# A change to a kernel

A Trainium2 kernel in raw Bass. Each change is traced through the code before it is run; then its result is given, and at the end why.

## The inputs

From the reference program:

~~~python
D_MODEL = 1024
BATCH = 1
SEQ = 256
DEPTH = 1
MEM_LEN = 256
MLA_NOPE = 128
MLA_ROPE = 64
MLA_V = 128
MLA_HEADS = D_MODEL // MLA_V
MLA_KV_RANK = 256
GLA_HEADS = 4
GLA_DK = D_MODEL // 2 // GLA_HEADS
GLA_DV = D_MODEL // GLA_HEADS
GLA_GATE_RANK = 16
GLA_GATE_NORMALIZER = 16.0
GLA_CHUNK = 64
MEM_HEADS = 4
MEM_DQK = 64
MEM_DV = D_MODEL // MEM_HEADS
N_BRANCHES = 3
D_FF = 4 * D_MODEL
ATTN_BLOCK = 128
ROPE_THETA = 10000.0
EPS = 1e-6
IN_SPLITS = (
    MLA_HEADS * (MLA_NOPE + MLA_ROPE),
    MLA_KV_RANK,
    MLA_ROPE,
    GLA_HEADS * GLA_DK,
    GLA_HEADS * GLA_DK,
    GLA_HEADS * GLA_DV,
    GLA_GATE_RANK,
    GLA_HEADS * GLA_DV,
    MEM_HEADS * MEM_DQK,
    N_BRANCHES * D_MODEL,
)
D_IN = sum(IN_SPLITS)
GRID_W = 64
CTX_LEN = 256
HEAD_DIM = 64
A_HEADS = 8
A_KV_HEADS = 2
A_GROUPS = A_HEADS // A_KV_HEADS
B_HEADS = 8
B_KV_HEADS = 2
B_GROUPS = B_HEADS // B_KV_HEADS
WINDOW = 128
BLOCK = 128
D_FF_2 = 2816
CONV_WIDTH = 3
LN_EPS = 1e-5
N_MOD = 6
def setup_inputs(seed=0):
    out = dict(first_inputs(seed))
    for name, value in second_inputs(seed + 1).items():
        if name != "x":
            out[name + "_2"] = value
    return out
def setup_inputs(seed=0):
    import zlib
    import numpy as np
    out = dict(_drawn_inputs(seed))
    spreads = {}
    factors = {'g_mix': 4.041,
     'b_gate': 8.0,
     'g_ckv': 8.0,
     'g_q_nope': 8.0,
     'g_k_nope': 8.0,
     'g_q_rope': 8.0,
     'g_k_rope': 8.0,
     'b_gla_gate': 8.0,
     'g_gla_out': 8.0,
     'g_mem': 8.0,
     'g_q_mem': 8.0,
     'g_k_mem': 8.0,
     'g_ffn': 3.334,
     'ctx_2': 8.0,
     'c_ctx_2': 6.141,
     'b_mod_2': 5.738,
     'b_in_2': 8.0,
     'attn_sink_2': 8.0,
     'q_norm_g_2': 8.0,
     'k_norm_g_2': 8.0,
     'w_branch_b_2': 2.958,
     'ln1_b_2': 2.876,
     'conv_b_2': 8.0,
     'ln2_b_2': 2.85}
    for name, (base, spread) in spreads.items():
        noise = np.random.default_rng([zlib.crc32(name.encode()), seed]).standard_normal(out[name].shape)
        drawn = base * np.exp(spread * noise) if base else spread * noise
        out[name] = jnp.asarray(drawn.astype(out[name].dtype))
    for name, factor in factors.items():
        out[name] = (out[name] * factor).astype(out[name].dtype)
    return out
~~~

## The kernel

This version passes the check below. Parts that the changes do not touch are left out, as marked.

~~~python
from contextlib import ExitStack
import numpy as np
import concourse.bass as bass
import concourse.mybir as mybir
F32 = mybir.dt.float32
F32R = mybir.dt.float32r
I32 = mybir.dt.int32
I8 = mybir.dt.int8
ALU = mybir.AluOpType
ACT = mybir.ActivationFunctionType
AX = mybir.AxisListType
P = 128
D = 1024
SEQ = 256
T = SEQ // P
KT = D // P
NEG = -1e30
EPS = 1e-6
H_MLA, NOPE, ROPE, V_MLA, KV_RANK = 8, 128, 64, 128, 256
H_GLA, DK_GLA, DV_GLA, GATE_RANK = 4, 128, 256, 16
H_MEM, DQ_MEM, DV_MEM = 4, 64, 256
# ... lines 22 to 24 left out
COL = {}
for _name, _w in WIDTHS.items():
    COL[_name] = sum(WIDTHS[n] for n in list(WIDTHS)[:list(WIDTHS).index(_name)])
HEADS, KVH, HD = 8, 2, 64
GROUP = HEADS // KVH
# ... lines 30 to 34 left out
RING = 4
UNIT = 2
COLS = 512
AHEAD = 3
class Order:
    def __init__(self, eng, sem):
        self.eng, self.sem, self.n, self.i, self.per = eng, sem, 0, None, 0
    def done(self, ins):
        self.n += 1
        ins.then_inc(self.sem, 1)
        self.eng.wait_ge(self.sem, self.n if self.i is None else self.n + self.per * self.i)
    def enter(self, i, per):
        self.i, self.per, self.n0 = i, per, self.n
# ... lines 48 to 69 left out
        self.no, self.unit, self.landed, self.cols = {}, {}, [], []
# ... lines 71 to 77 left out
        self.units = len(self.landed)
    def bank(self, name):
        return self.no[name] % 2, self.no[name] // 2
PLAN = Plan()
# ... lines 82 to 89 stand in the diff
MOD_LOOP = 3
# ... lines 91 to 93 left out
MLA_PAIRS, AB_PAIRS = H_MLA // 2, HEADS * T
AB_FILL = ["IN3", "IN4", "IN5", "IN6", "BA0", "BA1"]
AB_LAST = 2
def mla_units(j):
    return (1, 3, 4, 6, 8)[min(j, MLA_PAIRS)]
def ab_units(j):
# ... lines 100 to 106 stand in the diff
    out = ["vec.0"] + g("me", 4) + ["vec.1", "vec.2", "vec.3"] + g("h", 4) + ["aT", "z.0", "z.1", "mqT", "mkT", "ck"]
    out += attention_t("MEM", H_MEM)
    out += g("gqT", 2) + g("gkT", 2) + mod(0, 4) + g("go", 4)
    out += ["qn.0", "qn.1", "qn.2", "qn.3", "qr.0", "qr.1", "kp"] + g("kn", 4)
# ... lines 111 to 120 stand in the diff
    out = []
# ... lines 122 to 128 left out
def pairs_t(name, n, extra={}):
    out = []
    for p in range(n):
        out += [f"{name}.PT{2 * p}", f"{name}.PT{2 * p + 1}", f"{name}.O{p}"] + extra.get(p, [])
    return out
T_USE = uses(t_names())
S_USE = uses([f"MEM.{i}" for i in range(H_MEM)] + ["gla.0.0", "gla.0.1", "gla.off"]
# ... lines 136 to 150 left out
def hybrid_kernel(nc, a, out):
    ctx = ExitStack()
    with ctx:
        def sem(name):
            return ctx.enter_context(nc.semaphore(name))
        def sb(name, shape, dt=F32, room=None):
            room = base if room is None else room
            v = nc.alloc_sbuf_tensor_at(name, shape, dt, offset=room.at)
            room.take(int(np.prod(shape[1:])) * (1 if dt is I8 else 4))
            return v
        base = Room(16512)
        acc = [ctx.enter_context(nc.psum_tensor(f"acc{i}", [P, T, COLS], F32)) for i in range(2)]
        tb = [ctx.enter_context(nc.psum_tensor(f"turned{i}", [P, COLS], F32)) for i in range(2)]
# ... lines 164 to 168 left out
        lta = [sb(f"lta_{n}", [P, KT, SEQ], F32R) for n in ("hi", "lo")]
        ident = sb("ident", [P, P])
# ... lines 171 to 177 left out
        x3c = sb("x3c", [P, 16])
# ... lines 179 to 182 left out
        bias = sb("bias", [P, 2, COLS])
        wm = sb("wm", [P, KT // UNIT, UNIT, COLS])
        modrow = sb("modrow", [STRIP_ROWS, COLS])
        turn = sb("turn", [P, 2, COLS])
        prob = sb("prob", [P, 2, COLS])
        probT = sb("probT", [P, 2, COLS])
        work = sb("work", [P, T, D])
        stat = sb("stat", [P, 8, 16])
        soft = sb("soft", [P, 4, 10])
# ... lines 192 to 218 left out
        o_mla = ar(4096, T, D)
# ... lines 220 to 242 left out
        room = ar(4096, T * H_MLA, NOPE)
# ... lines 244 to 248 left out
        ltb = [sb(f"ltb_{n}", [P, KT, SEQ], F32R, shared) for n in ("hi", "lo")]
        last = shared.here()
        kvx = sb("kvx", [P, T, COLS], F32, shared)
# ... lines 252 to 257 left out
        three = later.here()
        qkv = sb("qkv", [P, T, 1536], F32, three)
        qT = [sb(f"qT_{b}", [P, HEADS // 2, SEQ], F32, three) for b in "ab"]
# ... lines 261 to 267 stand in the diff
        actT = [sb(f"act_{n}", [P, FT2, SEQ], F32R, four) for n in ("hi", "lo")]
        upv = [prob, probT]
        conv = [sb("conv", [P, 4, SEQ], F32, four)[:], work[:, 0].rearrange("p (j s) -> p j s", j=4)]
        sig = sb("sig", [P, 2, SEQ], F32, last)
        tap = sb("tap", [P, 4, 4], F32, last)
        landed = [sem(f"weights_landed{i}") for i in range(RING)]
        hi_ready, split_ready, unit_used = sem("hi_ready"), sem("split_ready"), sem("unit_used")
        panel_out = [sem(f"panel_out{i}") for i in range(2)]
        t_full = [sem(f"turned_full{i}") for i in range(2)]
        t_free = [sem(f"turned_free{i}") for i in range(2)]
        s_full = [sem(f"scores_full{i}") for i in range(2)]
        s_free = [sem(f"scores_free{i}") for i in range(2)]
        lt_hi, lt_ready = sem("stationary_hi"), sem("stationary_ready")
        soft_ready = sem("maxima_ready")
        mod_landed = [sem(f"mod_landed{i}") for i in range(KT // UNIT)]
# ... lines 283 to 292 left out
        def ev(name):
            if name not in once:
                once[name] = sem(name)
            return once[name]
# ... lines 297 to 312 left out
        def keys(eng, done, br):
            k0, x0 = 768 * br + 512, 256 * br
            for t in range(T):
                turned_keys = heads(work[:, t, 512:640], KVH)
                rope_2d(eng, done, turned_keys, heads(qkv[:, t, k0:k0 + 128], KVH), KVH, t, work[:, t, 640:1024])
                for j, src in enumerate((turned_keys, heads(kvx[:, t, x0:x0 + 128], KVH))):
                    done(eng.tensor_copy(kdup[:, j, t, :].rearrange("p (h e c) -> p h e c", e=2, c=HD),
                                         src.unsqueeze(2).broadcast_to([P, KVH, 2, HD])))
            eng.sem_inc(ev(("kA_normed", "kB_normed")[br]), 1)
        def queries(eng, done, br, t):
# ... lines 323 to 329 stand in the diff
                    (heads(kvx[:, t, 256:384], KVH), stat[:, 3, 4 + 2 * t:6 + 2 * t], "k_norm_g_2",
                     heads(qT[1][:, 2 + t, 0:128], KVH)))
        BIASED = ["G20", "G21", "G10", "G11", "G00", "G01", "CX"] + [f"IN{c}" for c in range(7)]
        STEPS = {"MEM": (0, H_MEM), "MLA": (H_MEM, H_MLA), "AB": (H_MEM + H_MLA, 2 * HEADS * T)}
        n_gate = {n: i for i, n in enumerate(BIASED)}
        def lt_done(name, g=3):
            return 4 * LT_ORDER.index(name) + g + 1
        block = ctx.enter_context(nc.Block())
        def rows(w, k):
            return w[k * UNIT * P:(k + 1) * UNIT * P, :].rearrange("(k p) n -> p k n", p=P)
        def loads_of(name, k):
            w, w2 = a["w_in"], a["w_in_2"]
            kind, c = name.rstrip("0123456789"), int("".join(ch for ch in name if ch.isdigit()) or 0)
            if kind == "MK":
                first, n = [(0, 256), (256, COLS), (256 + COLS, COLS)][c]
# ... lines 345 to 453 left out
        def _(pool):
# ... lines 455 to 522 left out
            pool.sem_inc(ev("rope_turned"), 1)
# ... lines 524 to 527 left out
            for t in range(T):
                for v, _, _, square in normed(t):
                    order.done(pool.tensor_tensor(square, v, v, ALU.mult))
                pool.sem_inc(ev("ab_sq"), 1)
            pool.wait_ge(ev("ab_inverse"), 1)
            for t in range(T):
                for v, s, gain, _ in normed(t):
# ... lines 535 to 541 stand in the diff
                queries(pool, order.done, 1, t)
            pool.sem_inc(ev("qB_normed"), 1)
            pool.sem_inc(conv_free, 2)
            def conv_product(c, i=None):
# ... lines 546 to 552 left out
                pool.tensor_tensor(lo, cv[:, 2:4], hi.bitcast(F32), ALU.subtract).then_inc(conv_mul, 1)
                pool.wait_ge(conv_mul, c + 1 + 2 * d)
                pool.sem_inc(conv_free, 1)
# ... lines 556 to 560 left out
            conv_product(10)
# ... lines 562 to 568 stand in the diff
                last = k == units_of(name) - 1
                if k == 0 and 0 in tokens:
                    pe.wait_ge(panel_out[s], cnt + 1 + dc)
                if 0 in tokens:
                    pe.wait_ge(split_ready, RING + u + 1 + du)
                for t in tokens:
                    for kk in range(UNIT):
                        tok = slice(t * P, (t + 1) * P)
                        pairs = [(1, whi), (0, whi), (0, wlo)]
                        for j, (part, w) in enumerate(pairs):
                            ins = pe.matmul(acc[s][:, t, 0:n], lhs[part][:, kt0 + kk, tok], w[:, u % RING, kk, 0:n],
                                            start=(k == 0 and kk == 0 and j == 0),
# ... lines 581 to 593 stand in the diff
                        lt_wait(new, k)
                    unit(name, k, lhs, n)
            def t_begin(name):
                b, k = T_USE[name]
                pe.wait_ge(t_free[b], k + 1)
                return tb[b], t_full[b]
            def turn_tokens(name, src, kts=KT, ready=None, per=2, groups=None, after=0):
                for g in groups or range(kts // 2):
                    if ready and g % per == 0:
                        pe.wait_ge(ev(ready), after + g // per + 1)
# ... lines 604 to 614 left out
            def attend(name, n, scores, blocks, values, fill_a=None, fill_b=None, after=None):
# ... lines 616 to 619 left out
                for i in range(n + 1):
                    if i + 1 < n:
                        score(i + 1)
                    if i < n:
# ... lines 624 to 626 left out
                        pe.wait_ge(s_free[b], k + 2)
# ... lines 628 to 634 left out
                    if i >= 1:
                        b, k = T_USE[f"{name}.PT{i - 1}"]
                        pe.wait_ge(t_free[b], k + 2)
                        bank, full = t_begin(f"{name}.O{i - 1}")
# ... lines 639 to 651 stand in the diff
                        b, k = S_USE[f"{name}.{i}"]
                        pe.wait_ge(s_free[b], k + 2)
                        bank, full = t_begin(f"{name}.PT{i}")
                        for j in range(blocks):
                            ins = pe.transpose(bank[:, P * j:P * j + P], prob[:, e, P * j:P * j + P], ident[:])
                        ins.then_inc(full, 1)
                    if p + 1 < n:
                        score(p + 1)
                    fill_units(p + 1)
                    for e in range(2):
                        b, k = T_USE[f"{name}.PT{2 * p + e}"]
# ... lines 663 to 668 stand in the diff
                bank, full = t_begin(f"mod.{c}")
# ... lines 670 to 672 left out
                for k in range(KT // UNIT):
                    pe.wait_ge(mod_landed[k], 16 * (c + 1))
                    for kk in range(UNIT):
                        kt = UNIT * k + kk
# ... lines 677 to 679 left out
                    ins.then_inc(mod_free if kt < KT - 1 else full, 1)
# ... lines 681 to 688 left out
            def lt_wait(name, g=3):
                pe.wait_ge(lt_ready, lt_done(name, g))
# ... lines 691 to 911 left out
            for c in range(2):
                for k in range(D_FF // P // UNIT):
# ... lines 914 to 925 left out
                    if c == 0 and k % 2 == 0:
                        for g in range(2):
                            b, n = T_USE[f"WU{k // 2}.{g}"]
                            pe.wait_ge(t_free[b], n + 2)
                    unit(f"WD{c}", k, ff)
            for k in range(4):
                if k == 1:
                    p, n = PLAN.bank("WD1")
                    pe.wait_ge(panel_out[p], n + 2)
                    turn_tokens("x2", x, groups=(2, 3))
# ... lines 936 to 955 stand in the diff
                            c = P * (2 * g + j)
                            ins = pe.transpose(bank[:, 256 * j + P * t:256 * j + P * t + P],
                                               work[:, t, c:c + P], ident[:])
                    ins.then_inc(full, 1)
            def turned(*names):
                for g in names:
# ... lines 962 to 970 stand in the diff
                return p // (HEADS // 2 * T), p % (HEADS // 2 * T) // T, p % T
            def ab_scores(p, banks):
                br, hp, t = ab_pair(p)
                if p == AB_PAIRS // 2:
                    turned("kB.0", "kB.1", "qB.0", "qB.1")
                return [pe.matmul(banks[e][:, :], qT[br][64 * e:64 * e + 64, hp, P * t:P * t + P],
                                  kT[br][64 * e:64 * e + 64, 2 * hp // GROUP, :], start=True, stop=True)
# ... lines 978 to 1035 stand in the diff
            for k in range(4):
                if k == 2:
                    turn_tokens("ym", ym, ready="ym_ready", per=1, groups=(2, 3))
                lt_wait("ym", k)
# ... lines 1040 to 1047 left out
                    ins.then_inc(full, 1)
            for t in range(T):
# ... lines 1050 to 1056 stand in the diff
                    turn_x3(1)
                lt_wait("x3", k // 2)
                unit("UP0", k, ltb, tokens=(0,))
            for k in range(RING):
                lt_wait("x3", 2 + k // 2)
                unit("UP0", k, ltb, tokens=(1,))
            def conv_turn(c, i=None):
                s, k = PLAN.bank(f"UP{c}")
                pe.wait_ge(panel_out[s], k + 2 + (i if i is not None else 0))
                for g in range(2):
                    b, k = T_USE[f"UP{c}.{g}"]
                    pe.wait_ge(t_free[b], k + 1 + (2 * i if i is not None else 0))
# ... lines 1069 to 1087 left out
        def last_unit(name):
            return PLAN.unit[name] + units_of(name) - 1
        @block.scalar
        def _(act):
# ... lines 1092 to 1100 left out
            def ahead(pos):
                while cursor[0] < min(pos + AHEAD, PLAN.units):
                    split(cursor[0])
                    cursor[0] += 1
# ... lines 1105 to 1111 left out
            def lt_act(name, lt, groups=range(4), before=None):
                for g in groups:
                    if before:
                        before(g)
                    b, k = T_USE[f"{name}.{g}"]
                    act.wait_ge(t_free[b], k + 2)
                    act.copy(lt[0][:, 2 * g:2 * g + 2, :].rearrange("p a b -> p (a b)"), turn[:, g % 2])\
                        .then_inc(lt_hi, 1)
# ... lines 1120 to 1144 left out
            def attend_pairs(name, n, exps, first, units, blocks, between=None, after=None):
                def exp(p):
                    for e in range(2):
                        i = 2 * p + e
                        g = STEPS[name][0] + i
                        b, _ = S_USE[f"{name}.{i}"]
                        act.wait_ge(soft_ready, g + 1)
                        exps(i, e, g % 4, sc[b]).then_inc(s_free[b], 1)
                ahead(first)
                exp(0)
                for p in range(n):
                    ahead(first + units(p))
                    if p >= 1:
                        b, k = T_USE[f"{name}.O{p - 1}"]
                        act.wait_ge(t_full[b], k + 1)
                    for e in range(2):
                        t_out(f"{name}.PT{2 * p + e}", probT[:, e, 0:P * blocks], P * blocks)
                    if between:
                        between(p)
                    if p + 1 < n:
                        exp(p + 1)
                    else:
                        ahead(first + units(n))
                    if after:
                        after(p)
# ... lines 1170 to 1346 left out
            u0 = PLAN.unit["WU1"]
# ... lines 1348 to 1362 left out
            ahead(PLAN.unit["IN0"] - 1)
# ... lines 1364 to 1370 stand in the diff
                ahead(last_unit(name) + 1)
                act.wait_ge(panel_out[s], k + 2)
                act.activation(gate2[:, :, c:c + COLS], gate2[:, :, c:c + COLS], ACT.Sigmoid).then_inc(gate_sig, 1)
# ... lines 1374 to 1376 left out
            def keys_out(br):
                for g in range(KVH):
                    t_out(f"{('kA', 'kB')[br]}.{g}", kT[br][:, g, :])
# ... lines 1380 to 1387 stand in the diff
                    act.activation(soft[:, row, 6:7], GAIN["attn_sink_2"][:, h:h + 1], ACT.Exp,
                                   bias=soft[:, row, 2:3], scale=-1.0)
                return act.activation(prob[:, slot, :], bank[:], ACT.Exp, bias=soft[:, row, 2:3],
                                      scale=HD ** -0.5, accum_out=soft[:, row, 4:5])
            def ab_between(i):
                if i == 1:
                    sqrt("ab", stat[:, 2:4, :])
            def ab_after(i):
                if i == AB_KEYS:
# ... lines 1397 to 1410 stand in the diff
            def root(name, t):
                act.wait_ge(ev(f"{name}_var"), t + 1)
                v = stat[:, 1, 3 + 2 * t:4 + 2 * t]
                act.activation(v, v, ACT.Sqrt).then_inc(ev(f"{name}_std"), 1)
# ... lines 1415 to 1428 stand in the diff
            act.activation(stat[:, 0, 8:9], one_col[:], ACT.Sqrt)
            u0 = PLAN.unit["UP0"] - AHEAD
            ahead(u0 + 1)
# ... lines 1432 to 1479 left out
        def _(dve):
# ... lines 1481 to 1494 left out
            def ahead(pos):
                while cursor[0] < min(pos + AHEAD, PLAN.units):
                    split(cursor[0])
                    cursor[0] += 1
# ... lines 1499 to 1589 left out
            def attend(name, n, maxima, sums, weigh, at_scores, at_turn, after=None):
                def softmax(i):
# ... lines 1592 to 1595 left out
                    maxima(i, soft[:, g % 4], sc[b]).then_inc(soft_ready, 1)
                softmax(0)
                for i in range(n + 1):
                    if i + 1 < n:
                        softmax(i + 1)
                    if i >= 1:
                        b, k = S_USE[f"{name}.{i - 1}"]
                        dve.wait_ge(s_free[b], k + 2)
                        sums(i - 1, soft[:, (STEPS[name][0] + i - 1) % 4])
                    ahead(at_turn(i))
                    if i >= 1:
                        b, k = T_USE[f"{name}.O{i - 1}"]
                        dve.wait_ge(t_full[b], k + 1)
# ... lines 1609 to 1615 stand in the diff
                    for e in range(2):
# ... lines 1617 to 1637 stand in the diff
                b, k = T_USE[f"vec.{g}"]
                dve.wait_ge(t_full[b], k + 1)
                if g < 2:
                    first, n = ((0, 8), (8, 88))[g]
# ... lines 1642 to 1647 left out
                dve.sem_inc(t_free[b], 1)
# ... lines 1649 to 1758 left out
            ins.then_inc(t_free[b], 1)
            dve.wait_ge(t_free[b], k + 2)
            dve.sem_inc(ev("ck_turned"), 1)
# ... lines 1762 to 1768 left out
            def mem_maxima(i, s, bank):
                done(dve.tensor_reduce(s[:, 0:2], bank[:].rearrange("p (t k) -> p t k", t=T), AX.X, ALU.max))
# ... lines 1771 to 1776 stand in the diff
                if 1 <= i < 3:
# ... lines 1778 to 1785 left out
                    if i == 1:
                        dve.wait_ge(ev("c_sig"), 1)
                        done(dve.tensor_tensor(sic[:], sic[:], vcol[:, ROWS["c_2"][0]:ROWS["c_2"][0] + 16], ALU.mult))
                        dve.sem_inc(ev("sic_ready"), 1)
# ... lines 1790 to 1910 left out
            def mla_after(p):
# ... lines 1912 to 1918 left out
            def mix(c):
                part = slice(COLS * c, COLS * c + COLS)
                b, k = T_USE[f"MLA.O{MLA_PAIRS // 2 * (c + 1) - 1}"]
                dve.wait_ge(t_free[b], k + 2)
# ... lines 1923 to 1932 stand in the diff
            for c in range(2):
                name, part = f"WO{c}", slice(COLS * c, COLS * c + COLS)
                p = panel_wait(name)
                frees(name, dve.tensor_tensor(x[:, :, part], x[:, :, part], p[:], ALU.add))
                dve.sem_inc(ev("x1_ready"), 1)
# ... lines 1938 to 2019 left out
            def ab_step(i):
                return i // (HEADS * T), 2 * (i % (HEADS * T) // (2 * T)) + i % 2, i // 2 % T
            def ab_maxima(i, s, bank):
                br, h, t = ab_step(i)
# ... lines 2024 to 2027 left out
                if br == 0:
# ... lines 2029 to 2042 stand in the diff
                        dve.wait_ge(ev("ab_sq"), t + 1)
                        norm_sums(t)
                    var(stat[:, 2:4, :], HD).then_inc(ev("ab_var"), 1)
                elif i == 1:
                    inverse("ab", stat[:, 2:4, :])
                    dve.sem_inc(ev("ab_inverse"), 1)
                elif i == 2:
                    done(dve.scalar_tensor_tensor(x3c[:, 0:8], modc[:, 32:40], 1.0, ln1c[:, 0:8], ALU.add, ALU.mult))
                    done(dve.scalar_tensor_tensor(x3c[:, 8:16], modc[:, 32:40], 1.0, ln1c[:, 8:16], ALU.add, ALU.mult))
# ... lines 2052 to 2064 stand in the diff
                dve.wait_ge(gate_sig, 6 + 2 * br + 2)
                g = gate2[:, :, D * br + COLS * c:D * br + COLS * c + COLS]
                if br == 0:
                    frees(name, dve.tensor_tensor(ym[:, :, part], p[:], g, ALU.mult))
                else:
                    for e in range(2):
                        half = slice(256 * e, 256 * e + 256)
                        ins = dve.tensor_tensor(g[:, :, half], p[:, :, half], g[:, :, half], ALU.mult)
                        done(ins) if e == 0 else frees(name, ins)
# ... lines 2074 to 2081 stand in the diff
                lt_dve("ym", lta, groups=(2 * c, 2 * c + 1))
            def residual(src, g, t):
                part = slice(COLS * g, COLS * g + COLS)
                p = acc[PLAN.bank(f"{src}{g}")[0]]
                ins = dve.tensor_tensor(work[:, t, part], p[:, t], gate_row[:, part], ALU.mult)
                if t == T - 1:
                    frees(f"{src}{g}", ins)
                else:
                    done(ins)
                done(dve.scalar_tensor_tensor(x[:, t, part], x[:, t, part], ALPHA, work[:, t, part], ALU.mult, ALU.add))
# ... lines 2092 to 2095 left out
            def spread_of(name, t):
                v = stat[:, 1, 3 + 2 * t:4 + 2 * t]
                done(dve.bn_aggr(stat[:, 1, 2 + 2 * t:4 + 2 * t], stat[:, 4 + t, 0:12]))
                dve.tensor_scalar(v, v, 1.0, LN_EPS, ALU.mult, ALU.add).then_inc(ev(f"{name}_var"), 1)
# ... lines 2100 to 2104 left out
            def first_half(gate, src):
                panel_wait(f"{src}0")
# ... lines 2107 to 2116 stand in the diff
                for half in (slice(0, COLS), slice(COLS, D)):
                    dve.tensor_scalar(x[:, t, half], x[:, t, half], mean_of(t), v, ALU.subtract, ALU.mult)\
                       .then_inc(ev("x3_ready"), 1)
            def x3_low(t, g):
                n = 2 * t + g
                dve.wait_ge(lt_hi, lt_done("x3", n))
                part = slice(P * t, P * t + P)
                dve.tensor_tensor(ltb[1][:, 4 * g:4 * g + 4, part], turn[:, n % 2].rearrange("p (j s) -> p j s", j=4),
                                  ltb[0][:, 4 * g:4 * g + 4, part].bitcast(F32), ALU.subtract).then_inc(lt_ready, 1)
# ... lines 2126 to 2130 left out
            u0 = PLAN.unit["UP0"] - AHEAD
            ahead(u0 + 2)
# ... lines 2133 to 2145 stand in the diff
                dve.tensor_copy(tap[:].rearrange("p v (g f) -> p v g f", g=2), v).then_inc(ev("tap_ready"), 1)
            def conv_taps(c, i=None):
                d, cv = i if i is not None else 0, conv[c % 2]
                for pair in range(2):
# ... lines 2150 to 2157 left out
                    dve.sem_inc(t_free[b], 1)
                dve.sem_inc(ev("conv_sums"), 1)
            ahead(PLAN.unit["UP1"])
            u0 = PLAN.unit["UP1"]
# ... lines 2162 to 2176 left out
            for t in range(T):
# ... lines 2178 to 2184 stand in the diff
            for t in range(T):
# ... lines 2186 to 2188 left out
                else:
                    dve.wait_ge(unit_used, RING + last_unit("DN1") + 1)
# ... lines 2191 to 2222 left out
~~~

## The check

Each version is built for the chip and then run in the instruction-level simulator with its race detector on. The run must end, and the outputs must be finite and agree with the reference within bounds. A version can fail by a data race, a semaphore race, a deadlock, NaN or inf, wrong values, a read of memory that it has not written, or a refusal by the build. The simulator fills memory that was never written with NaN and refuses most reads of bytes that still belong to an earlier tile.

## Change 1, to the kernel above

~~~diff
--- before.py
+++ after.py
@@ -82,8 +82,9 @@
 def uses(names, banks=2):
     return {n: (i % banks, i // banks) for i, n in enumerate(names)}
 GATE_COLS = {"gate1": (16, ("mod.4", "mod.5")), "gate2": (40, ("mod.10", "mod.11"))}
-AB_KEYS, AB_QUERIES, AB_OUT = 5, 6, 8
-AB_GATE = 1
+AB_KEYS, AB_QUERIES = 5, 6
+AB_SPAN = 4
+AB_GATE = 4
 MOD_CTX = 4
 STRIPS = 4
 STRIP_ROWS = 32 * (STRIPS - 1) + 2
@@ -100,7 +101,7 @@
     return min((4 * KT + 2 * KT // 2) // UNIT - AB_LAST, j + 2)
 def units_done(units, total):
     return next(p for p in range(AB_PAIRS) if units(p + 1) >= total)
-IN_DONE, BA_DONE = [units_done(ab_units, 4 * c) for c in (1, 2, 3, 4)], AB_PAIRS - 1
+IN_DONE = [units_done(ab_units, 4 * c) + 1 for c in (1, 2, 3, 4)]
 def t_names():
     g = lambda n, k: [f"{n}.{i}" for i in range(k)]
     mod = lambda first, n: [f"{v}.{c}" for c in range(first, first + n) for v in ("mod", "modt")]
@@ -111,10 +112,9 @@
     out += pairs_t("MLA", MLA_PAIRS)
     out += g("y", 4) + g("hc", 4) + g("h2", 4)
     out += [f"WU{c}.{i}" for c in range(8) for i in range(2)] + g("mod", 12)[MOD_CTX:]
-    out += g("x2", 4) + g("kA", 2) + g("qA", 2)
-    out += pairs_t("AB", AB_PAIRS, {AB_GATE: g("gate1", 2), AB_KEYS: g("kB", 2), AB_QUERIES: g("qB", 2),
-                                    AB_OUT: g("oab", 4)[:2]})
-    out += g("oab", 4)[2:] + g("ym", 4) + g("x3", 4)[:2] + g("gate2", 2) + g("x3", 4)[2:]
+    out += g("x2", 4) + g("qA", 2) + g("kA", 2)
+    out += pairs_t("AB", AB_PAIRS, {AB_GATE: g("gate1", 2), AB_KEYS: g("kB", 2), AB_QUERIES: g("qB", 2)})
+    out += g("ym", 4) + g("x3", 4)[:2] + g("gate2", 2) + g("x3", 4)[2:]
     out += [f"UP{c}.{i}" for c in range(11) for i in range(2)]
     return out
 def attention_t(name, n, extra={}):
@@ -261,7 +261,8 @@
         kT = [sb(f"kT_{b}", [P, KVH, 2 * SEQ], F32, three) for b in "ab"]
         kdup = sb("kdup", [P, 2, T, KVH * 2 * HD], F32, three)
         gate2 = sb("gate2", [P, T, 2 * D], F32, three)
-        oab = sb("oab", [P, T, D], F32, three)
+        oabT = sb("oabT", [P, KT, SEQ], F32, three)
+        inverse_row = sb("inverse_row", [P, P], F32, three)
         ym = work
         four = later.here()
         lnrow = sb("lnrow", [P, 2, D], F32, four)
@@ -323,7 +324,7 @@
             src = heads(qkv[:, t, 768 * br:768 * br + 512], HEADS)
             rope_2d(eng, done, heads(work[:, t, 0:512], HEADS), src, HEADS, t, work[:, t, 640:1024])
         def normed(t):
-            room = oab[:, t, 512:1024]
+            room = oabT[:, 4 * t + 2:4 * t + 4, :].rearrange("p a b -> p (a b)")
             return ((heads(qkv[:, t, 768:1280], HEADS), stat[:, 2, 8 * t:8 * t + 8], "q_norm_g_2", heads(room, HEADS)),
                     (heads(qkv[:, t, 1280:1408], KVH), stat[:, 3, 2 * t:2 * t + 2], "k_norm_g_2",
                      heads(qT[1][:, t, 0:128], KVH)),
@@ -535,7 +536,7 @@
                     order.done(pool.tensor_tensor(v, v, s.unsqueeze(2).broadcast_to([P, v.shape[1], HD]), ALU.mult))
                     order.done(pool.tensor_tensor(v, v, GAIN[gain].unsqueeze(1).broadcast_to([P, v.shape[1], HD]), ALU.mult))
             pool.wait_ge(ev("qA_normed"), 1)
-            b, k = T_USE["qA.1"]
+            b, k = T_USE["kA.1"]
             pool.wait_ge(t_full[b], k + 1)
             keys(pool, order.done, 1)
             for t in range(T):
@@ -562,7 +563,7 @@
         @block.tensor
         def _(pe):
             pe.sem_inc(unit_used, RING)
-            def unit(name, k, lhs, n=COLS, first_kt=None, i=None, per=0, tokens=range(T)):
+            def unit(name, k, lhs, n=COLS, first_kt=None, i=None, per=0, tokens=range(T), announce=False):
                 u, (s, cnt) = PLAN.unit[name] + k, PLAN.bank(name)
                 du, dc = (per * i, per // 8 * i) if i is not None else (0, 0)
                 kt0 = UNIT * k if first_kt is None else first_kt
@@ -581,13 +582,13 @@
                                             stop=(last and kk == UNIT - 1 and j == 2))
                 if T - 1 in tokens:
                     ins.then_inc(unit_used, 1)
-                elif last and name in ("OUT1", "DN1"):
+                elif announce:
                     ins.then_inc(ev(f"{name}_first_tokens"), 1)
             def tokens_in_turn(name, lhs):
                 n = units_of(name)
                 for t in range(T):
                     for k in range(n - RING, n):
-                        unit(name, k, lhs, tokens=(t,))
+                        unit(name, k, lhs, tokens=(t,), announce=(t == 0 and k == n - 1))
             def panel(name, lhs, n=COLS, new=None):
                 for k in range(units_of(name)):
                     if new:
@@ -639,13 +640,15 @@
                         values(i - 1, bank, probT[:, (STEPS[name][0] + i - 1) % 2, :]).then_inc(full, 1)
                     if after:
                         after(i)
-            def attend_pairs(name, n, scores, blocks, values, fill_units, after=None):
+            def attend_pairs(name, n, scores, blocks, values, fill_units, after=None, fill_rest=None):
                 def score(p):
                     banks = [s_begin(f"{name}.{2 * p + e}") for e in range(2)]
                     for ins, (_, full) in zip(scores(p, [bank for bank, _ in banks]), banks):
                         ins.then_inc(full, 1)
                 score(0)
                 fill_units(0)
+                if fill_rest:
+                    fill_rest(0)
                 for p in range(n):
                     for e in range(2):
                         i = 2 * p + e
@@ -663,6 +666,8 @@
                         pe.wait_ge(t_free[b], k + 2)
                     bank, full = t_begin(f"{name}.O{p}")
                     values(p, bank).then_inc(full, 1)
+                    if fill_rest:
+                        fill_rest(p + 1)
                     if after:
                         after(p)
             def mod_panel(c):
@@ -936,20 +941,20 @@
                 lt_wait("x2", k)
                 unit("IN0", k, lta)
             panel("IN1", lta)
-            def turn_keys(br):
+            def turn_keys(br, groups=range(KVH)):
                 name = ("kA", "kB")[br]
                 pe.wait_ge(ev(f"{name}_normed"), 1)
-                for g in range(KVH):
+                for g in groups:
                     bank, full = t_begin(f"{name}.{g}")
                     for j in range(2):
                         for t in range(T):
                             ins = pe.transpose(bank[:, 256 * j + P * t:256 * j + P * t + P],
                                                kdup[:, j, t, P * g:P * g + P], ident[:])
                     ins.then_inc(full, 1)
-            def turn_queries(br):
+            def turn_queries(br, groups=range(2)):
                 name = ("qA", "qB")[br]
                 pe.wait_ge(ev(f"{name}_normed"), 1)
-                for g in range(2):
+                for g in groups:
                     bank, full = t_begin(f"{name}.{g}")
                     for j in range(2):
                         for t in range(T):
@@ -962,9 +967,10 @@
                     b, k = T_USE[g]
                     pe.wait_ge(t_free[b], k + 2)
             for k in range(4):
-                if k == 3:
+                if k == 1:
+                    turn_queries(0)
+                elif k == 3:
                     turn_keys(0)
-                    turn_queries(0)
                 unit("IN2", k, lta)
             turned("kA.0", "kA.1", "qA.0", "qA.1")
             def ab_pair(p):
@@ -978,58 +984,56 @@
                         for e in range(2)]
             def ab_values(p, bank):
                 br, hp, t = ab_pair(p)
+                group = HD * (2 * hp // GROUP)
+                for kt in range(4):
+                    v = qkv[:, kt, 768 * br + 640:768 * br + 768] if kt < 2 else \
+                        kvx[:, kt - 2, 256 * br + 128:256 * br + 256]
+                    for e in range(2):
+                        pe.matmul(bank[HD * e:HD * e + HD, 0:P], v[:, group:group + HD],
+                                  probT[:, e, P * kt:P * kt + P], start=(kt == 0), stop=(kt == 3))
+                pe.wait_ge(ev("ab_sums"), p + 1)
                 for e in range(2):
-                    for kt in range(4):
-                        v = qkv[:, kt, 768 * br + 640:768 * br + 768] if kt < 2 else \
-                            kvx[:, kt - 2, 256 * br + 128:256 * br + 256]
-                        ins = pe.matmul(bank[:, HD * e:HD * e + HD], probT[:, e, P * kt:P * kt + P],
-                                        v[:, HD * (2 * hp // GROUP):][:, 0:HD], start=(kt == 0), stop=(kt == 3))
+                    ins = pe.matmul(bank[HD * e:HD * e + HD, P:2 * P],
+                                       soft[:, (2 * p + e) % 4, 8:9].broadcast_to([P, HD]), ident[:],
+                                    start=True, stop=True)
                 return ins
-            def ab_unit(j):
+            def ab_unit(j, tokens=range(T)):
                 if j < 16:
-                    unit(AB_FILL[j // 4], j % 4, lta)
+                    unit(AB_FILL[j // 4], j % 4, lta, tokens=tokens)
                     return
-                if j == 16:
+                if j == 16 and 0 in tokens:
                     lt_wait("oab", 1)
-                unit(AB_FILL[4 + (j - 16) // 2], j % 2, ltb, first_kt=2 * (j % 2))
-            def ab_fill(p):
+                unit(AB_FILL[4 + (j - 16) // 2], j % 2, ltb, first_kt=2 * (j % 2), tokens=tokens)
+            def ab_fill(p, tokens):
                 for j in range(ab_units(p - 1) if p else 0, ab_units(p)):
-                    ab_unit(j)
-            def turn_out(first, last):
-                for g in range(first, last):
-                    bank, full = t_begin(f"oab.{g}")
-                    for kk in range(2):
-                        for t in range(T):
-                            c = P * (2 * g + kk)
-                            ins = pe.transpose(bank[:, 256 * kk + P * t:256 * kk + P * t + P], oab[:, t, c:c + P], ident[:])
-                    ins.then_inc(full, 1)
-            def gate_rows(name):
+                    ab_unit(j, tokens)
+            def gate_rows(name, groups=range(2)):
                 first, made = GATE_COLS[name]
                 turned(*made)
-                for g in range(2):
+                for g in groups:
                     bank, full = t_begin(f"{name}.{g}")
                     for j in range(4):
                         c = first + 4 * g + j
                         ins = pe.transpose(bank[:, P * j:P * j + P], modc[:, c:c + 1].broadcast_to([P, P]), ident[:])
                     ins.then_inc(full, 1)
-            def ab_between(i):
+            def ab_turn(i, g):
                 if i == AB_GATE:
-                    gate_rows("gate1")
+                    gate_rows("gate1", (g,))
                 elif i == AB_KEYS:
-                    turn_keys(1)
+                    turn_keys(1, (g,))
                 elif i == AB_QUERIES:
-                    turn_queries(1)
-                elif i == AB_OUT:
-                    turned(f"AB.O{AB_PAIRS // 2 - 1}")
-                    turn_out(0, 2)
-            attend_pairs("AB", AB_PAIRS, ab_scores, 4, ab_values, ab_fill, after=ab_between)
+                    turn_queries(1, (g,))
+            def ab_rest(p):
+                if p > 0:
+                    ab_turn(p - 1, 0)
+                ab_fill(p, (1,))
+            attend_pairs("AB", AB_PAIRS, ab_scores, 4, ab_values, lambda p: ab_fill(p, (0,)), after=lambda p: ab_turn(p, 1),
+                         fill_rest=ab_rest)
             ab_unit(18)
-            turned(f"AB.O{AB_PAIRS - 1}")
-            turn_out(2, 4)
             ab_unit(19)
-            lt_wait("oab")
             for name in ("BB0", "BB1"):
                 for k in range(2):
+                    lt_wait("oab", 2 + k)
                     if name == "BB1" and k == 1:
                         turn_tokens("ym", ym, ready="ym_ready", per=1, groups=(0, 1))
                     unit(name, k, ltb, first_kt=4 + 2 * k)
@@ -1050,7 +1054,7 @@
                 for k in range(RING):
                     if t == T - 1 and k == RING - 1:
                         turn_x3(0)
-                    unit("OUT1", k, lta, tokens=(t,))
+                    unit("OUT1", k, lta, tokens=(t,), announce=(t == 0 and k == RING - 1))
             for k in range(RING):
                 if k == RING - 1:
                     gate_rows("gate2")
@@ -1364,7 +1368,6 @@
             lt_act("x2", lta, (0, 1))
             ahead(PLAN.unit["IN0"] + 1)
             lt_act("x2", lta, (2, 3))
-            ahead(PLAN.unit["IN3"])
             def gate2_sigmoid(n):
                 name, c = f"IN{3 + n}", COLS * n
                 s, k = PLAN.bank(name)
@@ -1380,8 +1383,10 @@
             def queries_out(br):
                 for g in range(2):
                     t_out(f"{('qA', 'qB')[br]}.{g}", qT[br][:, 2 * g:2 * g + 2, :].rearrange("p a b -> p (a b)"))
+            ahead(PLAN.unit["IN2"] + 1)
+            queries_out(0)
+            ahead(PLAN.unit["IN3"])
             keys_out(0)
-            queries_out(0)
             def ab_exps(i, slot, row, bank):
                 br, h = i // (HEADS * T), 2 * (i % (HEADS * T) // (2 * T)) + i % 2
                 if br == 0:
@@ -1397,14 +1402,18 @@
                     keys_out(1)
                 elif i == AB_QUERIES:
                     queries_out(1)
-                elif i == AB_OUT:
-                    lt_act("oab", ltb, (0, 1))
                 elif i == AB_GATE:
                     gate_row_out("gate1")
+                if i % AB_SPAN == 0 and i > 0:
+                    oab_hi(i // AB_SPAN - 1)
                 if i in IN_DONE:
                     gate2_sigmoid(IN_DONE.index(i))
+            def oab_hi(g):
+                b, k = T_USE[f"AB.O{AB_SPAN * (g + 1) - 1}"]
+                act.wait_ge(t_free[b], k + 2)
+                act.copy(ltb[0][:, 2 * g:2 * g + 2, :], oabT[:, 2 * g:2 * g + 2, :]).then_inc(lt_hi, 1)
             attend_pairs("AB", AB_PAIRS, ab_exps, PLAN.unit["IN3"], ab_units, 4, ab_between, ab_after)
-            lt_act("oab", ltb, (2, 3))
+            oab_hi(3)
             ahead(PLAN.unit["OUT0"])
             lt_act("ym", lta)
             ahead(PLAN.unit["UP0"] - AHEAD)
@@ -1415,14 +1424,15 @@
             def x3_turned(t, g):
                 n = 2 * t + g
                 b, k = T_USE[f"x3.{n}"]
-                act.wait_ge(t_full[b], k + 1)
-                if n >= 2:
-                    act.wait_ge(lt_ready, lt_done("x3", n - 2))
-                for j in range(4):
-                    c, part = 4 * g + j, slice(P * j, P * j + P)
-                    ins = act.activation(turn[:, n % 2, part], tb[b][:, part], ACT.Identity,
-                                         bias=x3c[:, 8 + c:9 + c], scale=x3c[:, c:c + 1])
-                ins.then_inc(t_free[b], 1)
+                if n < 3:
+                    act.wait_ge(t_full[b], k + 1)
+                    if n >= 2:
+                        act.wait_ge(lt_ready, lt_done("x3", n - 2))
+                    for j in range(4):
+                        c, part = 4 * g + j, slice(P * j, P * j + P)
+                        ins = act.activation(turn[:, n % 2, part], tb[b][:, part], ACT.Identity,
+                                             bias=x3c[:, 8 + c:9 + c], scale=x3c[:, c:c + 1])
+                    ins.then_inc(t_free[b], 1)
                 act.wait_ge(t_free[b], k + 2)
                 act.copy(ltb[0][:, 4 * g:4 * g + 4, P * t:P * t + P], turn[:, n % 2].rearrange("p (j s) -> p j s", j=4))\
                     .then_inc(lt_hi, 1)
@@ -1609,7 +1619,7 @@
                         weigh(i - 1, soft[:, (STEPS[name][0] + i - 1) % 4, 8:10], tb[b]).then_inc(t_free[b], 1)
                     if after:
                         after(i)
-            def attend_pairs(name, n, maxima, sums, weigh, first, units, after=None):
+            def attend_pairs(name, n, maxima, sums, weigh, first, units, after=None, early_sums=False):
                 def rows_of(p):
                     return [soft[:, (STEPS[name][0] + 2 * p + e) % 4] for e in range(2)]
                 def softmax(p):
@@ -1617,21 +1627,25 @@
                         b, k = S_USE[f"{name}.{2 * p + e}"]
                         dve.wait_ge(s_full[b], k + 1)
                         maxima(2 * p + e, rows_of(p)[e], sc[b]).then_inc(soft_ready, 1)
+                def inverses(p):
+                    for e in range(2):
+                        b, k = S_USE[f"{name}.{2 * p + e}"]
+                        dve.wait_ge(s_free[b], k + 2)
+                    r = (STEPS[name][0] + 2 * p) % 4
+                    sums(p, soft[:, r:r + 2])
                 ahead(first)
                 softmax(0)
                 for p in range(n):
+                    if early_sums:
+                        inverses(p)
                     ahead(first + units(p))
                     if p + 1 < n:
                         softmax(p + 1)
-                    for e in range(2):
-                        b, k = S_USE[f"{name}.{2 * p + e}"]
-                        dve.wait_ge(s_free[b], k + 2)
-                        sums(2 * p + e, rows_of(p)[e])
+                    if not early_sums:
+                        inverses(p)
                     b, k = T_USE[f"{name}.O{p}"]
                     dve.wait_ge(t_full[b], k + 1)
-                    for e in range(2):
-                        ins = weigh(2 * p + e, e, rows_of(p)[e][:, 8:10], tb[b])
-                    ins.then_inc(t_free[b], 1)
+                    weigh(p, rows_of(p), tb[b]).then_inc(t_free[b], 1)
                     if after:
                         after(p)
             def vectors(g):
@@ -1771,6 +1785,8 @@
                 return neg(s, 2, DQ_MEM ** -0.5)
             def sums2(i, s):
                 done(dve.reciprocal(s[:, 8:10], s[:, 4:6]))
+            def sums_of_pair(p, s):
+                done(dve.reciprocal(s[:, :, 8:10], s[:, :, 4:6]))
             def weigh2(dst, bank, r, n):
                 return dve.tensor_tensor(dst, bank[:, 0:T * n].rearrange("p (t c) -> p t c", t=T), spread(r, n), ALU.mult)
             def mem_after(i):
@@ -1923,10 +1939,13 @@
                 gate_on(f"G0{c}", o_mla)
                 done(dve.tensor_tensor(r_gla[:, :, part], r_gla[:, :, part], o_mla[:, :, part], ALU.add))
                 dve.sem_inc(ev("branches_mixed"), 1)
-            attend_pairs("MLA", MLA_PAIRS, mla_maxima, sums2,
-                         lambda i, e, r, bank: weigh2(o_mla[:, :, V_MLA * i:V_MLA * i + V_MLA],
-                                                      bank[:, 256 * e:256 * e + 256], r, V_MLA),
-                         PLAN.unit["G00"], mla_units, mla_after)
+            def mla_weigh(p, rows, bank):
+                for e in range(2):
+                    i = 2 * p + e
+                    ins = weigh2(o_mla[:, :, V_MLA * i:V_MLA * i + V_MLA], bank[:, 256 * e:256 * e + 256],
+                                 rows[e][:, 8:10], V_MLA)
+                return ins
+            attend_pairs("MLA", MLA_PAIRS, mla_maxima, sums_of_pair, mla_weigh, PLAN.unit["G00"], mla_units, mla_after)
             lt_dve("y", lta, groups=(0, 1))
             mix(1)
             lt_dve("y", lta, groups=(2, 3))
@@ -2029,14 +2048,19 @@
                     return dve.tensor_scalar(s[:, 2:3], s[:, 0:1], -HD ** -0.5, GAIN["attn_sink_2"][:, h:h + 1],
                                              ALU.mult, ALU.min)
                 return neg(s, 1, HD ** -0.5)
-            def ab_sums(i, s):
-                if ab_step(i)[0] == 0:
-                    done(dve.tensor_tensor(s[:, 4:5], s[:, 4:5], s[:, 6:7], ALU.add))
-                done(dve.reciprocal(s[:, 8:9], s[:, 4:5]))
-            def ab_weigh(i, e, r, bank):
-                br, h, t = ab_step(i)
-                c = 512 * br + HD * h
-                return dve.tensor_scalar(oab[:, t, c:c + HD], bank[:, HD * e:HD * e + HD], r[:, 0:1], None, ALU.mult)
+            def ab_sums(p, s):
+                if ab_step(2 * p)[0] == 0:
+                    done(dve.tensor_tensor(s[:, :, 4:5], s[:, :, 4:5], s[:, :, 6:7], ALU.add))
+                done(dve.reciprocal(s[:, :, 8:9], s[:, :, 4:5]))
+                dve.sem_inc(ev("ab_sums"), 1)
+            def ab_weigh(p, rows, bank):
+                br, h, t = ab_step(2 * p)
+                done(dve.tensor_copy(inverse_row[:], bank[:, P:2 * P]))
+                return dve.tensor_tensor(oabT[:, 4 * br + h // 2, P * t:P * t + P], bank[:, 0:P], inverse_row[:], ALU.mult)
+            def oab_lo(g):
+                dve.wait_ge(lt_hi, lt_done("oab", g))
+                dve.tensor_tensor(ltb[1][:, 2 * g:2 * g + 2, :], oabT[:, 2 * g:2 * g + 2, :],
+                                  ltb[0][:, 2 * g:2 * g + 2, :].bitcast(F32), ALU.subtract).then_inc(lt_ready, 1)
             def ab_after(i):
                 if i == 0:
                     for t in range(T):
@@ -2052,13 +2076,11 @@
                     done(dve.tensor_tensor(x3c[:, 8:16], x3c[:, 8:16], modc[:, 24:32], ALU.add))
                 elif i == AB_PAIRS // 2 - 1:
                     dve.wait_ge(ev("qB_normed"), 1)
-                elif i == AB_OUT:
-                    lt_dve("oab", ltb, groups=(0, 1))
+                if i % AB_SPAN == 0 and i > 0:
+                    oab_lo(i // AB_SPAN - 1)
                 if i in IN_DONE:
                     c = IN_DONE.index(i)
                     biased(f"IN{3 + c}", gate2[:, :, COLS * c:COLS * c + COLS])
-                if i == BA_DONE:
-                    merge(0, 0)
             def merge(br, c):
                 name, part = f"B{'AB'[br]}{c}", slice(COLS * c, COLS * c + COLS)
                 p = panel_wait(name)
@@ -2074,8 +2096,10 @@
                         y = ym[:, :, part][:, :, half]
                         done(dve.tensor_tensor(y, y, g[:, :, half], ALU.add))
                         dve.sem_inc(ev("ym_ready"), 1)
-            attend_pairs("AB", AB_PAIRS, ab_maxima, ab_sums, ab_weigh, PLAN.unit["IN3"], ab_units, ab_after)
-            lt_dve("oab", ltb, groups=(2, 3))
+            attend_pairs("AB", AB_PAIRS, ab_maxima, ab_sums, ab_weigh, PLAN.unit["IN3"], ab_units, ab_after,
+                         early_sums=True)
+            oab_lo(3)
+            merge(0, 0)
             merge(0, 1)
             for c in range(2):
                 merge(1, c)
@@ -2107,10 +2131,11 @@
                 for g in range(2):
                     b, k = T_USE[f"{gate}.{g}"]
                     dve.wait_ge(t_free[b], k + 2)
+                residual(src, 0, 0)
+                ahead(last_unit(f"{src}1") + 1 - AHEAD)
+                residual(src, 0, 1)
                 for t in range(T):
-                    residual(src, 0, t)
                     moments(0, t)
-                ahead(last_unit(f"{src}1") + 1 - AHEAD)
             def normalized(t):
                 spread_of("ln1", t)
                 v = inverse_spread("ln1", t)
@@ -2133,13 +2158,21 @@
             x3_low(0, 0)
             dve.wait_ge(unit_used, RING + last_unit("OUT1") + 1)
             residual("OUT", 1, 1)
+            ahead(u0 + 3)
             x3_low(0, 1)
-            ahead(u0 + 3)
             moments(1, 1)
             normalized(1)
             ahead(u0 + 4)
-            x3_low(1, 0)
-            x3_low(1, 1)
+            b, k = T_USE["x3.3"]
+            dve.wait_ge(lt_ready, lt_done("x3", 1))
+            dve.wait_ge(t_full[b], k + 1)
+            for j in range(4):
+                c, part = 4 + j, slice(P * j, P * j + P)
+                ins = dve.tensor_scalar(turn[:, 1, part], tb[b][:, part], x3c[:, c:c + 1], x3c[:, 8 + c:9 + c],
+                                        ALU.mult, ALU.add)
+            ins.then_inc(t_free[b], 1)
+            for g in range(2):
+                x3_low(1, g)
             def taps(c, i=None):
                 v = ccol[:].rearrange("p v (g f) -> p v g f", g=2)
                 v = v[:, :, :, 2 * c:2 * c + 2] if i is None else v[:, :, :, bass.ds(4 * i + 2 * c, 2)]
@@ -2178,7 +2211,7 @@
                 for g in range(2):
                     part = slice(COLS * g, COLS * g + COLS)
                     for i, op in enumerate((ALU.mult, ALU.add)):
-                        ahead(PLAN.unit["DN0"] + 3 + 2 * t + g)
+                        ahead(PLAN.unit["DN0"] + 5 + 2 * t + g)
                         done(dve.tensor_tensor(x[:, t, part], x[:, t, part], lnrow[:, i, part], op))
             dve.sem_inc(ev("x3_residual"), 1)
             first_half("gate2", "DN")
~~~

### Trace

1. The hunks, in order.
- Constants: AB_GATE 1→4, AB_SPAN=4, AB_OUT and BA_DONE removed, IN_DONE +1.
- t_names: qA goes before kA; the oab turns are removed from the `turned` banks.
- SBUF: `oab` becomes `oabT` [P,8,256], plus `inverse_row` [P,128]; the room in `normed` moves.
- Pool waits on kA.1 instead of qA.1.
- PE: `announce`, `fill_rest`, split turns, queries at IN2 k=1, transposed values plus an inverse matmul, fills split by token, BB waits per group.
- ACT: queries out first, `oab_hi`, x3.3 left to DVE.
- DVE: paired sums, `early_sums`, `ab_weigh` into oabT, `oab_lo`, merge(0,0) moved, residual and ahead orders, x3.3 affine, DN0 ahead +5.

2. oabT size and room. oab held 2·1024 floats; oabT holds 8·256, the same. Room `oabT[:, 4*t+2:4*t+4, :]` starts at float 1024t+512 and is 512 long, which are the bytes of `oab[:, t, 512:1024]`. Can a weigh overwrite squares still unread? Pair p writes tile 4·br+hp with hp = p%8//2: pairs 0,1→0, 2,3→1, 4→2. `norm_sums` runs in DVE `ab_after(0)`, four pairs before tile 2 is written.

3. `inverse_row` adds 512 B to `three`. The visible `three` tiles come to 12288+8192+8192+4096+16384+8192+512 = 57856 B. The room's limit is left out. The overlap with `four` grows only past conv's end by the visible sizes (8192+45056+4096 = 57344).

4. The values. `pe.matmul(bank[HD*e:HD*e+HD, 0:P], v[:, group:group+HD], probT...)` contracts 128 keys and gives 64 channels × 128 queries. Do the two interleaved groups clear each other's bits? Output partitions 0-63 and 64-127 are different quadrants, and the Trainium skill (PSUM) has `first_mm` clear the bank only on the quadrants written. The later start at columns P:2P clears bits but no data, after both sums are finished. Start partition 64 is an allowed column tile.

5. The inverse. The stationary is `soft[:, (2p+e)%4, 8:9].broadcast_to([P, HD])` against ident, so out[m,n] = soft[n], the reciprocal for query n. DVE's row is (STEPS+2p)%4 with STEPS = 4+8 = 12, so the rows agree: 0,1 for p=0; 2,3 for p=1; 2,3 for p=15. `modc[:, c:c+1].broadcast_to` is a stationary broadcast already in use. PE waits `ab_sums` ≥ p+1; DVE's `done(reciprocal)` precedes the increment. Is the row overwritten early? `inverses(p+2)` follows DVE's wait on t_full of O{p+1}, after PE's read for p.

6. `ab_weigh` copies columns P:2P to SBUF, waits through `done`, then multiplies, so only one input is in PSUM. All 128 partitions and both column ranges were written. Tile index: h//2 = (2p%16)//4, t = p%2, matching `ab_pair`. For p=9: br=1, hp=0, t=1 → tile 4, columns 128-255.

7. `early_sums` and a cycle? DVE at p waits exp(p) on both banks. ACT issues exp(p) in iteration p-1 after the PT copies, and needs `soft_ready` from softmax(p), which DVE did in iteration p-1. PE's PT transposes do not need `ab_sums`. For p=0, exp(0) follows softmax(0). No cycle here.

8. Fills. ab_units(j)=min(18, j+2): fill 0 has units 0,1; each later fill one; p=16 has unit 17. Token 0 precedes values(p-1), token 1 follows. DVE `ahead(first+units(p))` splits to index p+4, needing index p used; that is finished in fill_rest(p-1), or fill_rest(0) for p=0. A ring of four holds it. The accumulating banks for t=0 and t=1 are distinct.

9. IN_DONE: units_done gives 1,5,9,13, so 2,6,10,14. IN3's unit 3 gets token 1 after values(1); DVE reads in after(2). IN5 starts with fill 7 in loop 6, after IN3 was freed in after(2); IN6 in loop 10 after after(6); BA0 in loop 14 after after(10); BA1 after the loop, after after(14).

10. Turns. T order after AB.O4 is gate1.0, gate1.1. PE does ab_turn(4,0) in fill_rest(5), then ab_turn(4,1) in `after`. gate1.1 shares O4's bank; it waits for weigh(4), which DVE performs before `ab_after(4)`. DVE then waits `lt_hi` from ACT, which waits only for gate1 and O3. Keys at 5 and queries at 6 follow the same pattern.

11. `oab_hi(g)` at i=4,8,12 and at the end waits the t_free of O3, O7, O11, O15. Pairs 0-3 fill tiles 0,1, and so on; DVE is strict FIFO by the Trainium skill (TensorE), so earlier weighs precede the one that signals. Unit 16 waits `lt_wait("oab",1)`, met after i=8. BB unit k reads tiles 4+2k and waits group 2+k. BB0's panel waits merge(0,0), which needs only oab_lo(3) and BA0. ltb is first written at 4 instead of 8; its last earlier reader is left out, but the write waits on O3, behind PE's prior work.

12. Queries at IN2 k=1. ACT `ahead(IN2+1)` reaches unit IN2.3, needing IN1.3 used, so it does not wait on IN2. `ahead(IN3)` needs IN2.2, which PE runs after the qA turn. Does DVE run ahead past IN2.0 before giving `qA_normed`? Those DVE lines are left out and unchanged. Pool reusing kdup and work: kA.1 now follows qA.1 in PE order, so its wait covers both.

13. x3.3. DVE waits lt_ready of x3,1, so x3_low(0,1) and ACT's n=1 copy are done with turn[:,1]; then t_full, four tensor_scalars, t_free. ACT's n=3 waits `t_free` k+2 before copying; x3_low(1,1) waits that copy. x3_low(1,0) waits n=2, which needs only x3_low(0,0). PE turns x3.3 at UP0 k=3; its k=2 group needs x3_low(0,1), done earlier. No cycle.

14. `ahead(u0+3)` before x3_low(0,1) needs ACT's UP0.2; PE cannot reach the gate2 turn without that unit either way. `announce` marks t=0, k=last for OUT1 and `tokens_in_turn`, as before. In `first_half` the ahead moves past arithmetic only; its splits need src0's units, or DN1.6. DN0+5 reaches DN0+10 on the last trip, needing DN0.6 used; the last conv lines are left out.

15. Weighed: nothing printed breaks. The riskiest new access is PE's read of `soft[..., 8:9]`, closed by `pe.wait_ge(ev("ab_sums"), p + 1)`. Remaining risk is a deadlock through unseen DVE ahead calls near IN2 and DN0, or an unseen space limit. The forecast is that the version passes.

Verdict before the run: it passes the check (chance of passing: 73 in 100).

### Result

The version passed the check. It also gave the right result on a Trainium2 chip.

## Why change 1 passed

A near version failed with a data race:

~~~text
PsumBankConflict: PSUM bank conflict (core 0): Activation READ(turned1) and the earlier DVE READ(turned1) both use PSUM bank 5, partitions 0-31, and nothing orders them: the earlier instruction is DVE instruction #849 and engine Activation is only synchronized with DVE instructions through #845.
[cut]
~~~

From that version to this one:

~~~diff
--- before.py
+++ after.py
@@ -1425,16 +1425,14 @@
                 n = 2 * t + g
                 b, k = T_USE[f"x3.{n}"]
-                act.wait_ge(t_full[b], k + 1)
-                if n >= T:
-                    act.wait_ge(lt_ready, lt_done("x3", n - 2))
-                for j in range(4 if t == 0 else 2):
-                    c, part = 4 * g + j, slice(P * j, P * j + P)
-                    ins = act.activation(turn[:, n % 2, part], tb[b][:, part], ACT.Identity,
-                                         bias=x3c[:, 8 + c:9 + c], scale=x3c[:, c:c + 1])
-                ins.then_inc(ev("x3_turned"), 1)
-                act.wait_ge(ev("x3_turned"), n + 1)
-                if t > 0:
-                    act.wait_ge(ev("x3_shared"), g + 1)
-                act.sem_inc(t_free[b], 1)
+                if n < 3:
+                    act.wait_ge(t_full[b], k + 1)
+                    if n >= 2:
+                        act.wait_ge(lt_ready, lt_done("x3", n - 2))
+                    for j in range(4):
+                        c, part = 4 * g + j, slice(P * j, P * j + P)
+                        ins = act.activation(turn[:, n % 2, part], tb[b][:, part], ACT.Identity,
+                                             bias=x3c[:, 8 + c:9 + c], scale=x3c[:, c:c + 1])
+                    ins.then_inc(t_free[b], 1)
+                act.wait_ge(t_free[b], k + 2)
                 act.copy(ltb[0][:, 4 * g:4 * g + 4, P * t:P * t + P], turn[:, n % 2].rearrange("p (j s) -> p j s", j=4))\
                     .then_inc(lt_hi, 1)
@@ -2145,13 +2143,4 @@
                     dve.tensor_scalar(x[:, t, half], x[:, t, half], mean_of(t), v, ALU.subtract, ALU.mult)\
                        .then_inc(ev("x3_ready"), 1)
-            def x3_shared(g):
-                n = T + g
-                b, k = T_USE[f"x3.{n}"]
-                dve.wait_ge(t_full[b], k + 1)
-                for j in range(2, 4):
-                    c, part = 4 * g + j, slice(P * j, P * j + P)
-                    ins = dve.tensor_scalar(turn[:, n % 2, part], tb[b][:, part], x3c[:, c:c + 1], x3c[:, 8 + c:9 + c],
-                                            ALU.mult, ALU.add)
-                ins.then_inc(ev("x3_shared"), 1)
             def x3_low(t, g):
                 n = 2 * t + g
@@ -2175,6 +2164,12 @@
             normalized(1)
             ahead(u0 + 4)
-            for g in range(2):
-                x3_shared(g)
+            b, k = T_USE["x3.3"]
+            dve.wait_ge(lt_ready, lt_done("x3", 1))
+            dve.wait_ge(t_full[b], k + 1)
+            for j in range(4):
+                c, part = 4 + j, slice(P * j, P * j + P)
+                ins = dve.tensor_scalar(turn[:, 1, part], tb[b][:, part], x3c[:, c:c + 1], x3c[:, 8 + c:9 + c],
+                                        ALU.mult, ALU.add)
+            ins.then_inc(t_free[b], 1)
             for g in range(2):
                 x3_low(1, g)
~~~

The easiest place to break is the affine step that moves x3's second token tile out of PSUM, because two engines now share that work. The rule comes from the message, and the Trainium skill (PSUM) agrees: ScalarE and VectorE must not access one bank and quadrant at the same time, even when both only read and their columns are disjoint.

The near version split each of that tile's two turned banks by columns. Activation took `range(4 if t == 0 else 2)` and `x3_shared` on DVE took `range(2, 4)`. Both waited for `t_full`. Activation also waited for `lt_ready` of x3's group n - 2, which DVE gives before `x3_shared`, so nothing ordered the two reads of `turned1`. Which of x3.2 and x3.3 the pair belongs to is not printed.

Here each bank has one reader. `if n < 3:` keeps Activation on x3.0 to x3.2, and DVE alone reads x3.3 after `dve.wait_ge(t_full[b], k + 1)`. Consecutive names alternate banks, so x3.2 and x3.3 do not meet. For n = 3 Activation waits `act.wait_ge(t_free[b], k + 2)`, met by DVE's last `tensor_scalar`, and then reads only `turn` in SBUF.

The trace in hindsight. The forecast was right. Step 13 decided it through its t_full, t_free and copy order, but it never asked which engines read one PSUM bank, the near version's fault. Step 15 put the greatest risk at `ab_sums` instead.

Step 11, "needs only oab_lo(3) and BA0": merge(0,0) also waits `gate_sig` ≥ 8. Step 13, "needs only x3_low(0,0)": Activation's n = 2 also waits `t_full` for x3.2. Step 14, "moves past arithmetic only": `residual(src, 0, 1)` also holds `frees`, so that release now follows the ahead; harmless, since the ahead needs used units, not that bank.

Steps 3, 11, 12 and 14 rested partly on left-out lines. The pass settles their space and deadlock doubts for the simulator.

To carry over. When a change shares the evacuation of PSUM between ScalarE and VectorE, check that each bank has one reader at a time; splitting one bank by columns still conflicts, reads against reads included.
